# A change to a kernel

A Trainium2 kernel in raw Bass. Each change is traced through the code before it is run; then its result is given, and at the end why.

## The inputs

From the reference program:

~~~python
D_MODEL = 1024
BATCH = 1
SEQ = 512
DEPTH = 2
PLE_DIM = 256
Q_BLOCK = 128
RNN_WIDTH = 512
RNN_BLOCKS = 8
CONV_WIDTH = 4
LRU_C = 8.0
DSA_HEADS = 8
DSA_HEAD_DIM = 64
IDX_HEADS = 4
IDX_DIM = 64
DSA_TOPK_MAX = 256
MLA_HEADS = 16
MLA_Q_LORA = 512
MLA_KV_LORA = 256
MLA_NOPE = 64
MLA_ROPE = 32
MLA_V = 64
ROPE_BASE = 10000.0
D_FF = 4 * D_MODEL
DN_ALPHA = (2 * DEPTH) ** 0.25
DN_BETA = (8 * DEPTH) ** -0.25
LN_EPS = 1e-5
RMS_EPS = 1e-6
N_EVEN = (DEPTH + 1) // 2
N_ODD = DEPTH // 2
EVEN_SPLITS = (RNN_WIDTH, RNN_WIDTH, DSA_HEADS * DSA_HEAD_DIM, DSA_HEAD_DIM, DSA_HEAD_DIM,
               IDX_HEADS * IDX_DIM, IDX_DIM, IDX_HEADS)
EVEN_IN = sum(EVEN_SPLITS)
EVEN_MIX = RNN_WIDTH + DSA_HEADS * DSA_HEAD_DIM
MLA_DOWN = MLA_Q_LORA + MLA_KV_LORA + MLA_ROPE
MLA_MIX = MLA_HEADS * MLA_V
CTX_LEN = 256
GRID_W = 64
BLOCK = 128
WINDOW = 128
EPS = 1e-6
N_MOD = 6
D_FF_2 = 4 * D_MODEL
A_HEADS = 4
A_HEAD_DIM = D_MODEL // 8
A_WIDTH = A_HEADS * A_HEAD_DIM
B_HEADS = 8
def setup_inputs(seed=0):
    out = dict(first_inputs(seed))
    for name, value in second_inputs(seed + 1).items():
        if name != "x":
            out[name + "_2"] = value
    return out
def setup_inputs(seed=0):
    import zlib
    import numpy as np
    out = dict(_drawn_inputs(seed))
    spreads = {}
    factors = {'hy_conv_b': 6.707,
     'hy_ga_b': 8.0,
     'hy_gx_b': 8.0,
     'mla_q_norm': 8.0,
     'mla_kv_norm': 8.0,
     'norm1_g_2': 3.348,
     'mlstm_norm_g_2': 8.0,
     'swa_q_norm_g_2': 8.0,
     'swa_k_norm_g_2': 8.0,
     'swa_sink_2': 8.0,
     'c_q_norm_g_2': 8.0,
     'c_k_norm_g_2': 8.0}
    for name, (base, spread) in spreads.items():
        noise = np.random.default_rng([zlib.crc32(name.encode()), seed]).standard_normal(out[name].shape)
        drawn = base * np.exp(spread * noise) if base else spread * noise
        out[name] = __import__('jax').numpy.asarray(drawn.astype(out[name].dtype))
    for name, factor in factors.items():
        out[name] = (out[name] * factor).astype(out[name].dtype)
    return out
~~~

## The kernel

This version passes the check below. Parts that the changes do not touch are left out, as marked.

~~~python
from contextlib import ExitStack
import concourse.bass as bass
from concourse import mybir
F32 = mybir.dt.float32
ALU = mybir.AluOpType
ACT = mybir.ActivationFunctionType
AX = mybir.AxisListType
P = 128
D = 1024
KD = D // P
LAT, CTX = 512, 256
TOK = LAT + CTX
LT, CT = LAT // P, CTX // P
ALPHA = (2 * 2) ** 0.25
LN_EPS, RMS_EPS = 1e-5, 1e-6
NEG = -1e30
TAKEN = -3e38
RNN = 512
RC = RNN // P
DSA_H, DSA_D, TOPK = 8, 64, 128
IDX_H, IDX_D = 4, 64
MLA_H, NOPE, ROPE, MLA_V = 16, 64, 32, 64
QL, KVL = 512, 256
A_H = 4
B_H, B_KV, B_D = 8, 2, 64
C_H, C_KV = 8, 2
N_MOD = 6
FF = 4 * D
GROUPS = 4
CW = 512
NW = 2
WORK = 30200
CONST_SIZES = [("ident", P), ("ones", P), ("ones64", P), ("rot64", P), ("rot128", P), ("after", P), ("before", P),
               ("dist", LAT), ("pick", 4 * P), ("cosB", LAT), ("sinB", LAT), ("cosC", LAT), ("sinC", LAT),
               ("cosM", LAT), ("sinM", LAT), ("eps", 2)]
CONST = {}
# ... lines 37 to 40 left out
NCONST = _at
ROW_SIZES = [("ln1_g", 16), ("ln1_b", 16), ("ln2_g", 16), ("ln2_b", 16), ("conv_w", 16), ("conv_b", 4), ("ga_b", 4),
# ... lines 43 to 45 left out
ROW = {}
# ... lines 47 to 50 left out
NROW = _at
assert ROW["norm1"] == P and NROW == 2 * P
PLAN_A = [("hy_xr", 4), ("hy_yr", 4), ("hy_q", 4), ("hy_ki", 4), ("hy_v", 1), ("hy_gate", 8), ("idx", 6),
          ("dsa", 4 * DSA_H), ("hy_out", 8), ("ln_m0", 1), ("ln_v0", 1), ("ple_g0", 8), ("ple_p0", 8), ("mlp0", 64),
          ("ln_m1", 1), ("ln_v1", 1),
          ("mla_cq", 4), ("mla_kv", 2), ("mla_kr", 1), ("mla_s", 2), ("uq", 12), ("ukv", 16),
          ("mla", 4 * MLA_H), ("mla_out", 8), ("ln_m2", 1), ("ln_v2", 1), ("ple_g1", 8), ("ple_p1", 8),
          ("mlp1", 64), ("ln_m3", 1), ("ln_v3", 1),
          ("ada", 24),
          ("rms0", 1), ("ab_q", 4), ("ab_k", 4), ("ab_v", 6), ("ab_o", 4), ("ab_qb", 4), ("ab_kb", 2), ("ab_vb", 1),
          ("ab_g", 4), ("ab_n", 6), ("ab_r", 6), ("carry", 1), ("lstm", 48), ("swa", LT * B_H), ("swc", CT * B_H),
          ("ab_out", 8), ("rms1", 1), ("mlp2", 64),
          ("rms2", 1), ("c_q", 8), ("c_k", 2), ("c_v", 2), ("c_n", 10), ("c_r", 10), ("cat", LT * C_H), ("c_out", 8),
          ("rms3", 1), ("mlp3", 64)]
PLAN_B = [("load", 17), ("dsa", 4 * DSA_H), ("dsa_o", 4), ("mla", 4 * MLA_H), ("mla_o", 8), ("ka", 6), ("cols", 1),
          ("lstm", 48), ("hs", 8), ("swa", 6 * B_H), ("swa_o", 4), ("swc", CT * B_H), ("swc_o", 4),
          ("cat", 2 * LT * C_H), ("cat_o", 8), ("out", 8)]
def bases(plan):
    at, base = 0, {}
    for name, n in plan:
        base[name] = at
        at += n
    return base
BASE_A, BASE_B = bases(PLAN_A), bases(PLAN_B)
def build(nc, d, consts, out):
    with ExitStack() as ctx:
        def sb(name, shape):
            return ctx.enter_context(nc.sbuf_tensor(name, shape, F32))
        def sem(name):
            return ctx.enter_context(nc.semaphore(name))
# ... lines 81 to 85 left out
        mod = sb("mod", [P, 2, N_MOD * KD, 2])
        wbuf = sb("wbuf", [P, NW, 8, CW])
        work = sb("work", [P, WORK])
        psA = ctx.enter_context(nc.psum_tensor("psA", [P, 2, 1024], F32))
        psB = ctx.enter_context(nc.psum_tensor("psB", [P, 2, 512], F32))
        psO = ctx.enter_context(nc.psum_tensor("psO", [P, 1024], F32))
        C = {name: const[:, a:b] for name, (a, b) in CONST.items()}
        ident, ones = C["ident"], C["ones"]
        eps_ln, eps_rms = C["eps"][:, 0:1], C["eps"][:, 1:2]
        def vec(name, j):
            return vecT[:, ROW[name] + j:ROW[name] + j + 1]
        cursor = [0]
        def area(*shape, at=None):
            if at is not None:
                cursor[0] = at
            n = 1
            for s in shape:
                n *= s
            v = work[:, cursor[0]:cursor[0] + n]
            cursor[0] += n
            assert cursor[0] <= WORK, cursor[0]
            if len(shape) == 2:
                return v.rearrange("p (a b) -> p a b", b=shape[1])
            if len(shape) == 3:
                return v.rearrange("p (a b c) -> p a b c", b=shape[1], c=shape[2])
            if len(shape) == 4:
                return v.rearrange("p (a b c e) -> p a b c e", b=shape[1], c=shape[2], e=shape[3])
            return v
        xn, cn, pn, rows = area(LT, D, at=0), area(CT, D), area(2, LT, 256), area(2, P)
        hT, acc, gT = area(KD, TOK, at=0), area(KD, TOK), area(KD, TOK)
        nrm, rstd = area(TOK), area(TOK)
        xpad = area(RC, LAT + 3, at=0)
        xc, yg, qT = area(RC, LAT), area(RC, LAT), area(RC, LAT)
        kT, iqT, ikT, vN, iw = area(LAT), area(2, LAT), area(LAT), area(LT, DSA_D), area(LT, IDX_H)
        gr, gi, t2, mixT0 = area(RC, LAT), area(RC, LAT), area(RC, LAT), area(KD, LAT)
        isc, relu, pens = area(LAT), area(2, LAT), area(4, LAT)
        prob0, turn0, biasb = area(2, LAT), area(LAT), area(2, LAT)
        gw = area(2, RC, P)
        on0 = gr
        lru = area(RC, LAT, at=0)
        qf, kf, vM = area(MLA_H, LAT, at=0), area(MLA_H, LAT), area(LT, MLA_H * MLA_V)
        cqT, ckvT, sq1, rs1 = area(4, LAT), area(2, LAT), area(4, LAT), area(2, LAT)
        rt, krt = area(2, LAT), area(2, LAT)
        on1 = area(LT, D, at=2 * MLA_H * LAT + LT * D)
        prob1, turn1 = area(2, LAT), area(LAT)
        mixT1 = area(KD, LAT, at=0)
        mixT2 = area(KD, TOK, at=0)
        qkb = area(6, TOK)
        vb = area(6, P)
        stage2 = cursor[0]
        qaT, kaT, kaN = area(A_H, TOK), area(A_H, TOK), area(6, A_H * P)
# ... lines 137 to 139 left out
        hs = area(6, A_H, P, at=late)
        R0, R1, R2, R3 = area(2, TOK, at=0), area(2, TOK), area(2, TOK), area(2, TOK)
        sqb, rsb, rtb = area(TOK, at=0), area(TOK), area(LAT)
        Cn = area(2, A_H, P + 1, at=0)
        lw = area(2, 4, P + 1)
        row_out = [R1, gF, R2, R0, R3]
        prob2, turn2 = area(2, 640, at=stage2), area(2, 512)
        on2 = area(LT, 512)
        mixT3 = area(KD, LAT, at=0)
        qC = area(KD, LAT, at=KD * TOK)
        kC, vC = area(C_KV, TOK), area(6, 256)
        sqc, rsc, rtc = area(TOK), area(TOK), area(LAT)
        prob3, turn3, on3 = area(2, TOK), area(2, 512), area(LT, D)
        const_in, rows_in, x_in, p_in, bias_in = (sem(n) for n in
                                                 ("const_in", "rows_in", "x_in", "p_in", "bias_in"))
        gates_in = sem("gates_in")
        a_ready, a_free = [sem(f"a_ready{i}") for i in range(2)], [sem(f"a_free{i}") for i in range(2)]
        b_ready, b_free = [sem(f"b_ready{i}") for i in range(2)], [sem(f"b_free{i}") for i in range(2)]
        w_landed = [sem(f"w_landed{i}") for i in range(NW)]
# ... lines 159 to 161 left out
        S = {n: sem(n) for n in (
# ... lines 163 to 166 left out
        def A(stage, j):
            n = BASE_A[stage] + j
            return n % 2, n // 2
        def B(stage, j):
            n = BASE_B[stage] + j
            return n % 2, n // 2
        def get_a(eng, stage, j, more=0):
            s, c = A(stage, j)
            eng.wait_ge(a_ready[s], more + (c + 1))
            return psA[:, s, :], a_free[s]
        def get_b(eng, stage, j):
            s, c = B(stage, j)
            eng.wait_ge(b_ready[s], c + 1)
            return psB[:, s, :], b_free[s]
        def emptied(eng, stage, j):
            s, c = A(stage, j)
            eng.wait_ge(a_free[s], c + 1)
        def turned(eng, stage, j):
            s, c = B(stage, j)
            eng.wait_ge(b_free[s], c + 1)
        met = {}
        def meet(eng):
            met[eng.engine] = met.get(eng.engine, 0) + 1
            eng.drain().then_inc(stage_over, 1)
            eng.wait_ge(stage_over, 4 * met[eng.engine])
        def tile_cols(w, a, b, kt=KD):
            return w[:, a:b].rearrange("(k p) c -> p k c", p=P), kt, b - a
        chunks = []
        def chunk(stage, last, *copies):
            slot, pairs = wbuf[:, len(chunks) % NW], []
            for col, src, kt, cols, *pitch in copies:
                if isinstance(cols, int):
                    pairs.append((slot[:, 0:kt, col:col + cols], src))
                else:
                    pitch = pitch[0] if pitch else cols[1]
                    for k in range(kt):
                        dst = slot[:, k, :].rearrange("p (h c) -> p h c", c=pitch)
                        h0, c0 = col // pitch, col % pitch
                        pairs.append((dst[:, h0:h0 + cols[0], c0:c0 + cols[1]], src[:, k]))
            chunks.append((stage, last, pairs))
        def mlp_chunks(name):
            for n in range(4 * GROUPS):
                chunks.append((name, (name, 16 * (n // 4) + 4 * (n % 4) + 3), None))
# ... lines 210 to 216 left out
        def out_chunks(stage, w):
            for c in range(2):
                chunk(stage, (stage, 4 * c + 3), (0, *tile_cols(w, c * 512, c * 512 + 512)))
        def ple_chunks(l):
            for c in range(2):
                chunk(f"ple{l}", (f"ple_g{l}", 4 * c + 3), (0, *tile_cols(d["ple_w_gate"][l], c * 512, c * 512 + 512)))
            for c in range(2):
                chunk(f"ple{l}", (f"ple_p{l}", 4 * c + 3),
                      (0, *tile_cols(d["ple_w_proj"][l], c * 512, c * 512 + 512, 2)))
        out_chunks("hy_out", d["hy_w_out"][0])
        ple_chunks(0)
        mlp_chunks("mlp0")
        w = d["mla_w_down"][0]
        chunk("mla", ("mla_cq", 3), (0, *tile_cols(w, 0, 512)))
        chunk("mla", ("mla_kr", 0), (0, *tile_cols(w, 512, 800)), (288, *tile_cols(w, 784, 800)),
              (304, *tile_cols(w, 768, 784)))
        w = d["mla_w_uq"][0]
        def head_cols(w, kt, h0, width, a, b):
            v = w.rearrange("(k p) (h c) -> p k h c", p=P, c=width)[:, :, h0:h0 + 4, a:b]
            return v, kt, (4, b - a)
        for c in range(4):
            chunk("uq", ("uq", 3 * c + 2), (0, *head_cols(w, 4, 4 * c, 96, 0, 64)),
                  (256, *head_cols(w, 4, 4 * c, 96, 64, 96)), (384, *head_cols(w, 4, 4 * c, 96, 80, 96), 32),
                  (400, *head_cols(w, 4, 4 * c, 96, 64, 80), 32))
        w = d["mla_w_ukv"][0]
        for c in range(4):
            chunk("ukv", ("ukv", 4 * c + 3), (0, *head_cols(w, 2, 4 * c, 128, 0, 64)),
                  (256, *head_cols(w, 2, 4 * c, 128, 64, 128)))
        out_chunks("mla_out", d["mla_w_out"][0])
        ple_chunks(1)
        mlp_chunks("mlp1")
        for l in range(2):
            for c in range(12):
                chunk("ada", ("ada", 12 * l + c), (0, *tile_cols(d["ada_w_2"][l], c * 512, c * 512 + 512)))
        w = d["ab_w_in_2"][0]
        for c, name in enumerate(("ab_q", "ab_k", "ab_v", "ab_o")):
            chunk("ab", (name, 5 if name == "ab_v" else 3), (0, *tile_cols(w, c * 512, c * 512 + 512)))
        chunk("ab", ("ab_qb", 3), (0, *tile_cols(w, 2064, 2576)))
        chunk("ab", ("ab_g", 3), (0, *tile_cols(w, 2576, 2640)), (64, *tile_cols(w, 2576, 2640)),
              (128, *tile_cols(w, 2640, 2704)), (192, *tile_cols(w, 2640, 2704)),
# ... lines 257 to 265 left out
        first_chunk, landed = {}, []
        count = [0] * NW
        for n, (stage, _, copies) in enumerate(chunks):
# ... lines 269 to 271 left out
        MLP = {"mlp0": (d["mlp_w1"][0], d["mlp_w2"][0]), "mlp1": (d["mlp_w1"][1], d["mlp_w2"][1]),
               "mlp2": (d["mlp_w1_2"][0], d["mlp_w2_2"][0]), "mlp3": (d["mlp_w1_2"][1], d["mlp_w2_2"][1])}
        def weights(pe, stage, j, more=0):
            n = first_chunk[stage] + j
            pe.wait_ge(w_landed[n % NW], more + landed[n])
            return wbuf[:, n % NW]
        def dsa_logits(qt, h):
            r = slice(64 * (h % 2), 64 * (h % 2) + 64)
            return [(0, (qt + 1) * P, [(qT[r, h // 2, qt * P:qt * P + P], kT[r, 0:(qt + 1) * P])])]
        def mla_logits(qt, h):
            r = slice(0, NOPE + ROPE)
            return [(0, (qt + 1) * P, [(qf[r, h, qt * P:qt * P + P], kf[r, h, 0:(qt + 1) * P])])]
        def window(qt):
            return list(range(max(qt - 1, 0), min(qt + 2, LT)))
        def swa_logits(qt, h, lat=True):
            r = slice(64 * (h % 2), 64 * (h % 2) + 64)
            kv = 4 + h // (B_H // B_KV)
            q = qkb[r, h // 2, (0 if lat else LAT) + qt * P:(0 if lat else LAT) + qt * P + P]
            parts = [(0, CTX, [(q, qkb[r, kv, LAT:TOK])])]
            if lat:
                for i, b in enumerate(window(qt)):
                    parts.append((CTX + i * P, CTX + i * P + P, [(q, qkb[r, kv, b * P:b * P + P])]))
            return parts
        def swa_masks(qt, h):
            m = []
            for i, b in enumerate(window(qt)):
                if b != qt:
                    m.append((CTX + i * P, CTX + i * P + P, C["after"] if b < qt else C["before"]))
            return m
        def cat_logits(qt, h):
            q, kv = qC[:, h, qt * P:qt * P + P], h // (C_H // C_KV)
            return [(0, LAT, [(q, kC[:, kv, 0:LAT])]), (LAT, TOK, [(q, kC[:, kv, LAT:TOK])])]
        def swa_v(lat):
            def v(qt, kb, h):
                t = LT + kb if kb < CT else window(qt)[kb - CT]
                kv = h // (B_H // B_KV)
                return vb[:, t, kv * B_D:kv * B_D + B_D]
            return v
        diag = C["before"]
        ATT = {
            "dsa": dict(H=DSA_H, QT=LT, dv=DSA_D, nkb=lambda qt: qt + 1, logits=dsa_logits,
                        masks=lambda qt, h: [(0, (qt + 1) * P, biasb[:, h % 2, 0:(qt + 1) * P])],
                        v=lambda qt, kb, h: vN[:, kb, :], prob=prob0, turn=turn0, onat=on0, sink=False),
            "mla": dict(H=MLA_H, QT=LT, dv=MLA_V, nkb=lambda qt: qt + 1, logits=mla_logits,
                        masks=lambda qt, h: [(qt * P, qt * P + P, diag)],
                        v=lambda qt, kb, h: vM[:, kb, h * MLA_V:h * MLA_V + MLA_V], prob=prob1, turn=turn1, onat=on1,
                        sink=False),
            "swa": dict(H=B_H, QT=LT, dv=B_D, nkb=lambda qt: CT + len(window(qt)), logits=swa_logits, masks=swa_masks,
                        v=swa_v(True), prob=prob2, turn=turn2.rearrange("p a b -> p (a b)"), onat=on2, sink=True),
            "swc": dict(H=B_H, QT=CT, dv=B_D, nkb=lambda qt: CT, logits=lambda qt, h: swa_logits(qt, h, False),
                        masks=lambda qt, h: [], v=swa_v(False), prob=prob2,
                        turn=turn2.rearrange("p a b -> p (a b)"), onat=on2, sink=True),
            "cat": dict(H=C_H, QT=LT, dv=P, nkb=lambda qt: 6, logits=cat_logits, masks=lambda qt, h: [],
                        v=lambda qt, kb, h: vC[:, kb, (h // 4) * P:(h // 4) * P + P], prob=prob3,
                        turn=turn3.rearrange("p a b -> p (a b)"), onat=on3, sink=False),
        }
        n_o = {"dsa": 0, "mla": 4, "swa": 8, "swc": 12, "cat": 14}
        nmax, rsum, rinv, sink, sarg = small[:, 0:64], small[:, 64:128], small[:, 128:192], small[:, 192:200], small[:, 200:232]
        sp4, lz, ls, ls2, lacc = (small[:, 232 + 4 * i:236 + 4 * i] for i in range(5))
        m8 = small[:, 252:260]
        silu = small[:, 260:276]
# ... lines 333 to 338 left out
        crow = small[0:4, 614:626].rearrange("p (a b) -> p a b", b=6)
        den = small[:, 626:628]
        nsink = small[:, 630:638]
        bq8, cq8 = small[:, 638:639], small[:, 639:640]
        ln_squares = [KD * i for i in range(4)]
        rms_squares = [4 * KD + KD * i for i in range(4)]
        def turned_groups(name, qt):
            n = ATT[name]["nkb"](qt)
            return [range(g, min(g + 4, n)) for g in range(0, n, 4)]
        def units(name):
            s, at, r = ATT[name], 0, []
            for qt in range(s["QT"]):
                for h in range(s["H"]):
                    r.append((len(r), qt, h, at))
                    at += len(turned_groups(name, qt))
            return r
        def rows_of(ap):
            return ap.rearrange("(c p) -> c p", p=P)
        ROW_SRC = [("ln1_g", 0, rows_of(d["ln1_g"][0])), ("ln1_g", 8, rows_of(d["ln1_g"][1])),
# ... lines 358 to 370 left out
        ROWS_IN = 16 * (len(ROW_SRC) + 4)
        GATES_IN = 16 * 4
        BIAS_IN = 16 * 5
        LSTM_ORDER = [[4, 5, 0, 1, 2, 3], [5, 4, 3, 2, 1, 0]]
# ... lines 375 to 378 left out
            def used(n, more=0):
                if n >= NW:
                    s, c = A(*chunks[n - NW][1])
                    sp.wait_ge(a_ready[s], more + (c + 1))
# ... lines 383 to 393 left out
                def group(i, n0, more):
                    for c in range(4):
                        if c < 2:
                            src = w1[:, :, bass.ds(i * 1024 + c * CW, CW)]
                        else:
                            src = w2[bass.ds(i * 1024, 1024), (c - 2) * CW:(c - 1) * CW].rearrange("(k p) c -> p k c", p=P)
                        used(n0 + c, more)
                        sp.dma_start(wbuf[:, (n0 + c) % NW, :, :], src).then_inc(w_landed[(n0 + c) % NW], 16)
# ... lines 402 to 409 left out
        def _(pe):
            def product(stage, j, parts, more=0):
                s, c = A(stage, j)
                if c > 0:
                    pe.wait_ge(a_free[s], more + c)
                for a, b, pairs in parts:
                    m = 1
                    for e in pairs[0][0].shape[1:]:
                        m *= e
                    for i, (l, r) in enumerate(pairs):
                        ins = pe.matmul(psA[0:m, s, a:b], l, r, start=(i == 0), stop=(i == len(pairs) - 1))
                ins.then_inc(a_ready[s], 1)
            def turn(stage, j, parts):
                s, c = B(stage, j)
                if c > 0:
                    pe.wait_ge(b_free[s], c)
                for col, src in parts:
                    k, m = src.shape[0], src.shape[1]
                    ins = pe.transpose(psB[0:m, s, col:col + k], src, ident[0:k, 0:k])
                ins.then_inc(b_ready[s], 1)
            def features(w, col, rhs, n, kt=KD, m=P):
                return [(a, b, [(w[:, k, col:col + m], rhs[:, k, a:b]) for k in range(kt)])
                        for a, b in ((0, min(n, 512)), (512, n)) if b > a]
            def tokens(w, a, b, lhs, t, at, kt=KD):
                return (at, at + b - a, [(lhs[:, k, t * P:t * P + P], w[:, k, a:b]) for k in range(kt)])
            def linear(stage, chunk_stage, c0, rhs, n, nchunks=2, kt=KD):
                for c in range(nchunks):
                    w = weights(pe, chunk_stage, c0 + c)
                    for m in range(4):
                        product(stage, 4 * c + m, features(w, m * P, rhs, n, kt))
            def attention(name):
                s = ATT[name]
                us = units(name)
                def tail(u, qt, h, b0):
                    emptied(pe, name, u)
                    for g, kbs in enumerate(turned_groups(name, qt)):
                        turn(name, b0 + g, [((kb - kbs[0]) * P, s["prob"][:, u % 2, kb * P:kb * P + P]) for kb in kbs])
                    for g in range(len(turned_groups(name, qt))):
                        turned(pe, name, b0 + g)
                    n = n_o[name] + qt
                    if h == 0 and n > 0:
                        pe.wait_ge(o_free, n)
                    nkb = s["nkb"](qt)
                    for kb in range(nkb):
                        ins = pe.matmul(psO[:, h * s["dv"]:(h + 1) * s["dv"]], s["turn"][:, kb * P:kb * P + P],
                                        s["v"](qt, kb, h), start=(kb == 0), stop=(kb == nkb - 1))
                    if h == s["H"] - 1:
                        ins.then_inc(o_ready, 1)
                for u, qt, h, b0 in us:
                    product(name, u, s["logits"](qt, h))
                    if u >= 1:
                        tail(*us[u - 1])
                tail(*us[-1])
                pe.wait_ge(S["onat_set"], n_o[name] + s["QT"])
                width = s["H"] * s["dv"] // P
                for t in range(width):
                    turn(name + "_o", t, [(qt * P, s["onat"][:, qt, t * P:t * P + P]) for qt in range(s["QT"])])
            def layer_norm(i, x, n=LAT):
                product(f"ln_m{i}", 0, [(0, n, [(ones, x[:, k, 0:n]) for k in range(KD)])])
                pe.wait_ge(S["squared"], ln_squares[i] + KD)
                product(f"ln_v{i}", 0, [(0, n, [(ones, gT[:, k, 0:n]) for k in range(KD)])])
            def rms(i, n):
                pe.wait_ge(S["squared"], rms_squares[i] + KD)
                product(f"rms{i}", 0, [(a, b, [(ones, gT[:, k, a:b]) for k in range(KD)])
                                       for a, b in ((0, 512), (512, n)) if b > a])
            def mlp(name, index, n):
                with pe.Fori(0, GROUPS) as i:
                    for c in range(2):
                        w = weights(pe, name, c, i * 32)
                        for m in range(4):
                            product(name, 4 * c + m, features(w, m * P, hT, n), i * 8)
                    pe.wait_ge(S["hidden_set"], i * 8 + (32 * index + 8))
                    for c in range(2):
                        w = weights(pe, name, 2 + c, i * 32)
                        for m in range(4):
                            product(name, 8 + 4 * c + m, features(w, m * P, gT, n), i * 8)
            def ple(l):
                linear(f"ple_g{l}", f"ple{l}", 0, hT, LAT)
                linear(f"ple_p{l}", f"ple{l}", 2, pT[:, l], LAT, kt=2)
# ... lines 489 to 566 left out
            meet(pe)
            ple(1)
            meet(pe)
            mlp("mlp1", 1, LAT)
            meet(pe)
            layer_norm(3, acc)
            meet(pe)
            for l in range(2):
                for c in range(12):
                    w = weights(pe, "ada", 12 * l + c)
                    product("ada", 12 * l + c, [
                        (2 * m, 2 * m + 2, [(w[:, k, m * P:m * P + P], silu[:, 2 * k:2 * k + 2]) for k in range(KD)])
                        for m in range(4)])
            meet(pe)
            rms(0, TOK)
            meet(pe)
            linear("ab_q", "ab", 0, hT, TOK, 1)
            linear("ab_k", "ab", 1, hT, TOK, 1)
            w = weights(pe, "ab", 2)
# ... lines 586 to 611 left out
            def lstm_out(u):
                j, dr, h = lstm_units[u]
                t = LSTM_ORDER[dr][j]
                pe.wait_ge(S["score_set"], u + 1)
                pe.wait_ge(S["kw_set"], u + 1)
                s, c = B("lstm", u)
                pe.wait_ge(b_free[s], c)
                pe.matmul(psB[:, s, 0:P + 1], lw[:, u % 2, 1, 0:P], vaN[:, t, h, :], start=True, stop=True)
                pe.matmul(psB[:, s, 256:256 + P + 1], lw[:, u % 2, 2, 0:P], vaN[:, t, h, :],
                          start=True, stop=True).then_inc(b_ready[s], 1)
# ... lines 622 to 677 left out
        def _(act):
            def f(out, in_, func, **kw):
                return nc.scalar.activation(out, in_, func, **kw)
# ... lines 681 to 693 left out
            for dst, g in ((bI[:, 0:1], 0), (bI[:, 1:2], 2), (bF[:, 0:1], 1), (bF[:, 1:2], 3)):
                act.dma_start(dst, gb[g]).then_inc(bias_in, 16)
            act.dma_start(sink, d["swa_sink_2"][0:1, :].to_broadcast([P, B_H])).then_inc(bias_in, 16)
            meet(act)
            def attention(name, dst):
                s = ATT[name]
                us = units(name)
                def evacuate(u, qt, h, b0):
                    for g, kbs in enumerate(turned_groups(name, qt)):
                        ps, free = get_b(act, name, b0 + g)
                        f(s["turn"][:, kbs[0] * P:(kbs[-1] + 1) * P], ps[:, 0:len(kbs) * P], ACT.Copy).then_inc(free, 1)
                for u, qt, h, b0 in us:
                    c, n = qt * s["H"] + h, s["nkb"](qt) * P
                    act.wait_ge(S[name + "_max"], u + 1)
                    if s["sink"]:
                        f(sarg[:, c:c + 1], sink[:, h:h + 1], ACT.Exp, bias=nmax[:, c:c + 1])
                    slot, _ = A(name, u)
                    f(s["prob"][:, u % 2, 0:n], psA[:, slot, 0:n], ACT.Exp, bias=nmax[:, c:c + 1],
                      accum_out=rsum[:, c:c + 1]).then_inc(a_free[slot], 1)
                    if u >= 1:
                        evacuate(*us[u - 1])
                evacuate(*us[-1])
                for t in range(s["H"] * s["dv"] // P):
                    ps, free = get_b(act, name + "_o", t)
                    f(dst(t), ps[:, 0:s["QT"] * P], ACT.Copy).then_inc(free, 1)
            def root(stage, j, dst, n, width, eps, cols=None):
                ps, free = get_a(act, stage, j)
                f(dst, ps[:, 0:n], ACT.Sqrt, scale=1.0 / width, bias=eps).then_inc(free, 1)
            def layer_norm(i, x, n=LAT):
                for k in range(KD):
                    act.wait_ge(S["centered"], KD * i + k + 1)
                    f(gT[:, k, 0:n], x[:, k, 0:n], ACT.Square).then_inc(S["squared"], 1)
                root(f"ln_v{i}", 0, rstd[:, 0:n], n, D, eps_ln)
            def rms(i, n):
                for k in range(KD):
                    f(gT[:, k, 0:n], xT[:, k, 0:n], ACT.Square).then_inc(S["squared"], 1)
                root(f"rms{i}", 0, rstd[:, 0:n], n, D, eps_rms)
            def ple(l):
                for j in range(KD):
                    ps, free = get_a(act, f"ple_g{l}", j)
                    f(gT[:, j, 0:LAT], ps[:, 0:LAT], ACT.Sigmoid).then_inc(free, 1)
            def mlp(name, n):
                with act.Fori(0, GROUPS) as i:
                    for j in range(8):
                        ps, free = get_a(act, name, j, i * 8)
                        f(gT[:, j, 0:n], ps[:, 0:n], ACT.Relu).then_inc(free, 1)
                        act.drain()
                        f(gT[:, j, 0:n], gT[:, j, 0:n], ACT.Square).then_inc(S["hidden_set"], 1)
# ... lines 742 to 799 left out
            for c in range(4):
                for m in range(2):
                    ps, free = get_a(act, "uq", 3 * c + m)
                    h = 4 * c + 2 * m
                    f(qf[0:64, h, :], ps[0:64, 0:LAT], ACT.Copy, scale=scale)
                    f(qf[0:64, h + 1, :], ps[64:128, 0:LAT], ACT.Copy, scale=scale).then_inc(free, 1)
                act.wait_ge(S["rot_set"], c + 1)
                for e in range(4):
                    ins = f(qf[64:96, 4 * c + e, :], rt[32 * e:32 * e + 32, 0, :], ACT.Copy, scale=scale)
                ins.then_inc(S["rot_used"], 1)
            for c in range(4):
                for m in range(2):
                    ps, free = get_a(act, "ukv", 4 * c + m)
                    h = 4 * c + 2 * m
                    f(kf[0:64, h, :], ps[0:64, 0:LAT], ACT.Copy)
                    f(kf[0:64, h + 1, :], ps[64:128, 0:LAT], ACT.Copy).then_inc(free, 1)
            meet(act)
            attention("mla", lambda t: mixT1[:, t, :])
# ... lines 818 to 820 left out
            meet(act)
            ple(1)
            meet(act)
            mlp("mlp1", LAT)
            meet(act)
            layer_norm(3, acc)
            meet(act)
            meet(act)
            rms(0, TOK)
            meet(act)
            for m in range(4):
                ps, free = get_a(act, "ab_q", m)
                f(qaT[:, m, :], ps[:, 0:TOK], ACT.Copy).then_inc(free, 1)
            for m in range(4):
                ps, free = get_a(act, "ab_k", m)
                f(kaT[:, m, :], ps[:, 0:TOK], ACT.Copy, scale=P ** -0.5).then_inc(free, 1)
            for m in range(4):
                ps, free = get_a(act, "ab_o", m)
# ... lines 839 to 849 left out
            for t in range(6):
                ps, free = get_b(act, "ka", t)
                f(kaN[:, t, :], ps[:, 0:512], ACT.Copy).then_inc(free, 1)
            def head_norms(stage, first, n, tile, sq, rs, width, cols):
                for m in range(n):
                    if m >= 1:
                        act.wait_ge(S["rope_raw"], first + m)
                    f(sq[:, 0:cols(m)], tile(m), ACT.Square).then_inc(S["head_sq"], 1)
                    root(stage, m, rs[:, 0:cols(m)], cols(m), width, eps_rms)
# ... lines 859 to 954 left out
        def _(v):
# ... lines 956 to 972 left out
            def attention(name):
                s = ATT[name]
                def finish(qt):
                    n = n_o[name] + qt
                    H, dv = s["H"], s["dv"]
                    c = slice(qt * H, qt * H + H)
                    v.wait_ge(o_ready, n + 1)
                    if s["sink"]:
                        tt(rsum[:, c], rsum[:, c], sarg[:, c], ALU.add)
                        v.drain()
                    nc.vector.reciprocal(rinv[:, c], rsum[:, c])
                    v.drain()
                    for h in range(H):
                        ins = ts(s["onat"][:, qt, h * dv:h * dv + dv], psO[:, h * dv:h * dv + dv],
                                 rinv[:, qt * H + h:qt * H + h + 1], None, ALU.mult)
                    ins.then_inc(o_free, 1)
                    v.drain().then_inc(S["onat_set"], 1)
                for u, qt, h, _ in units(name):
                    c, n = qt * s["H"] + h, s["nkb"](qt) * P
                    ps, _ = get_a(v, name, u)
                    if name == "dsa":
                        v.wait_ge(S["bias_set"], u + 1)
                    ins = None
                    for a, b, m in s["masks"](qt, h):
                        ins = tt(ps[:, a:b], ps[:, a:b], m, ALU.add)
                    if ins is not None:
                        if name == "dsa":
                            ins.then_inc(S["bias_used"], 1)
                        v.drain()
                    ins = nc.vector.tensor_reduce(nmax[:, c:c + 1], ps[:, 0:n], AX.X, ALU.max, negate=True)
                    if s["sink"]:
                        v.drain()
                        ins = tt(nmax[:, c:c + 1], nmax[:, c:c + 1], nsink[:, h:h + 1], ALU.min)
                    ins.then_inc(S[name + "_max"], 1)
                    if h == 0 and qt > 0:
                        finish(qt - 1)
                finish(s["QT"] - 1)
            def layer_norm(i, x, gain, bias, j0, dst, n=LAT):
                ps, free = get_a(v, f"ln_m{i}", 0)
                ts(nrm[:, 0:n], ps[:, 0:n], 1.0 / D, None, ALU.mult).then_inc(free, 1)
                v.drain()
                for k in range(KD):
                    tt(x[:, k, 0:n], x[:, k, 0:n], nrm[:, 0:n], ALU.subtract).then_inc(S["centered"], 1)
                emptied(v, f"ln_v{i}", 0)
                nc.vector.reciprocal(rstd[:, 0:n], rstd[:, 0:n])
                v.drain()
                for k in range(KD):
                    stt(dst[:, k, 0:n], x[:, k, 0:n], vec(gain, j0 + k), rstd[:, 0:n], ALU.mult, ALU.mult)
                v.drain()
                for k in range(KD):
                    ts(dst[:, k, 0:n], dst[:, k, 0:n], vec(bias, j0 + k), None, ALU.add)
            def rms(i, layer, norm, first, n):
                for k in range(KD):
                    ts(aff[:, k, :], mod[:, layer, (first + 1) * KD + k, :], 1.0, vec(norm, 8 * layer + k),
                       ALU.add, ALU.mult)
                emptied(v, f"rms{i}", 0)
                nc.vector.reciprocal(rstd[:, 0:n], rstd[:, 0:n])
                v.drain()
                spans = [(0, LAT, 0)] + ([(LAT, n, 1)] if n > LAT else [])
                for k in range(KD):
                    for a, b, e in spans:
                        stt(hT[:, k, a:b], xT[:, k, a:b], aff[:, k, e:e + 1], rstd[:, a:b], ALU.mult, ALU.mult)
                v.drain()
                for k in range(KD):
                    for a, b, e in spans:
                        ts(hT[:, k, a:b], hT[:, k, a:b], mod[:, layer, first * KD + k, e:e + 1], None, ALU.add)
            def residual(stage):
                for m in range(KD):
                    ps, free = get_a(v, stage, m)
                    stt(xT[:, m, 0:LAT], xT[:, m, 0:LAT], ALPHA, ps[:, 0:LAT], ALU.mult, ALU.add).then_inc(free, 1)
            def gated(stage, layer, n):
                spans = [(0, LAT, 0)] + ([(LAT, n, 1)] if n > LAT else [])
                for m in range(KD):
                    ps, free = get_a(v, stage, m)
                    for a, b, e in spans:
                        ins = stt(xT[:, m, a:b], ps[:, a:b], mod[:, layer, 2 * KD + m, e:e + 1], xT[:, m, a:b],
                                  ALU.mult, ALU.add)
                    ins.then_inc(free, 1)
            def ple(l):
                emptied(v, f"ple_g{l}", 7)
                for j in range(KD):
                    ps, free = get_a(v, f"ple_p{l}", j)
                    tt(acc[:, j, 0:LAT], gT[:, j, 0:LAT], ps[:, 0:LAT], ALU.mult).then_inc(free, 1)
                v.drain()
                for j in range(KD):
                    stt(acc[:, j, 0:LAT], hT[:, j, 0:LAT], ALPHA, acc[:, j, 0:LAT], ALU.mult, ALU.add)
            def mlp(name, n):
                with v.Fori(0, GROUPS) as i:
                    for j in range(8):
                        ps, free = get_a(v, name, 8 + j, i * 8)
                        tt(acc[:, j, 0:n], acc[:, j, 0:n], ps[:, 0:n], ALU.add).then_inc(free, 1)
                    v.drain()
            def mlp_residual(layer, n):
                v.drain()
                for k in range(KD):
                    for a, b, e in [(0, LAT, 0)] + ([(LAT, n, 1)] if n > LAT else []):
                        stt(xT[:, k, a:b], acc[:, k, a:b], mod[:, layer, 5 * KD + k, e:e + 1], xT[:, k, a:b],
                            ALU.mult, ALU.add)
# ... lines 1071 to 1201 left out
            ple(1)
            meet(v)
            mlp("mlp1", LAT)
            meet(v)
            layer_norm(3, acc, "ln2_g", "ln2_b", 8, xT)
            meet(v)
            for l in range(2):
                for c in range(12):
                    ps, free = get_a(v, "ada", 12 * l + c)
                    for m in range(4):
                        ins = ts(mod[:, l, 4 * c + m, :], ps[:, 2 * m:2 * m + 2], vec("ada_b", 48 * l + 4 * c + m),
                                 None, ALU.add)
                    ins.then_inc(free, 1)
            meet(v)
            rms(0, 0, "norm1", 0, TOK)
            meet(v)
            nc.vector.memset(vaN[:, :, :, P:P + 1], 1.0)
            for t in range(6):
                ps, free = get_a(v, "ab_v", t)
                nc.vector.tensor_copy(vaN[:, t, :, 0:P], ps[:, 0:512].rearrange("p (h c) -> p h c", h=A_H)).then_inc(free, 1)
# ... lines 1222 to 1226 left out
            meet(v)
            def head_norms(norm_stage, rope_stage, first, n, tile, rs, tmp, gain, cos, sin):
                for m in range(n):
                    emptied(v, norm_stage, m)
# ... lines 1231 to 1288 left out
            def lstm_score(u):
                j, dr, h = lstm_units[u]
                ps, free = get_a(v, "lstm", u)
                v.wait_ge(S["exp_arg"], u + 1)
                if u >= 2:
                    s, c = B("lstm", u - 2)
                    v.wait_ge(b_ready[s], c + 1)
                tt(lw[:, u % 2, 1, 0:P], ps[:, 0:P], lw[:, u % 2, 0, 0:P], ALU.mult).then_inc(S["score_set"], 1)
                t = LSTM_ORDER[dr][j]
                ts(lw[:, u % 2, 3, :], ps[:, 512:512 + P + 1], gcol[:, 0, 6 * dr + t, h:h + 1], None,
                   ALU.mult).then_inc(free, 1)
# ... lines 1300 to 1372 left out
                    ps, free = get_b(v, "out", 2 * t + e)
                    nc.vector.tensor_copy(xn[:, t, 512 * e:512 * e + 512], ps).then_inc(free, 1)
            v.drain().then_inc(out_set, 1)
            meet(v)
        assert len(set(met.values())) == 1, met
LRU_HALF = 8.0 / 2
PRE_LSTM, POST_LSTM = 20, 16
def host_constants():
    import numpy as np
    c = np.zeros((P, NCONST), np.float32)
    def put(name, a):
        lo, hi = CONST[name]
        c[:a.shape[0], lo:hi] = a
    i = np.arange(P)
    put("ident", np.eye(P))
    put("ones", np.ones((P, P)))
    put("ones64", (i[:, None] // 64 == i[None] // 64) * 1.0)
    for name, w in (("rot64", 64), ("rot128", 128)):
        r = np.zeros((P, P))
        for o in range(P):
            b, e = o // w * w, o % w
            if e < w // 2:
                r[b + e + w // 2, o] = -1
            else:
                r[b + e - w // 2, o] = 1
        put(name, r)
    put("after", np.where(i[:, None] <= i[None], 0.0, NEG))
    put("before", np.where(i[:, None] >= i[None], 0.0, NEG))
    put("dist", (LAT - P + i[:, None] - np.arange(LAT)[None]) * 1.0)
    pick = np.zeros((4, 4, P))
    for h in range(4):
        pick[h, h] = 1
    put("pick", pick.reshape(4, 4 * P))
    f = np.float32
    def axial(dim):
        rows = LAT // 64
        row = np.repeat(np.arange(rows), 64).astype(f)
        col = np.tile(np.arange(64), rows).astype(f)
        n = dim // 4
        inv = f(10000.0) ** (-np.arange(n, dtype=f) / f(n))
        ang = np.concatenate([row[:, None] * inv, col[:, None] * inv], -1)
        return np.cos(ang).T, np.sin(ang).T
    for name, dim in (("B", 64), ("C", 128)):
        cs, sn = axial(dim)
        put("cos" + name, np.tile(cs, (P // (dim // 2), 1)))
        put("sin" + name, np.tile(sn, (P // (dim // 2), 1)))
    freq = f(10000.0) ** (-np.arange(0, ROPE, 2, dtype=f) / f(ROPE))
    ang = (np.arange(LAT, dtype=f)[:, None] * freq[None]).T
    cs, sn = np.cos(ang), np.sin(ang)
    put("cosM", np.tile(np.concatenate([cs, cs]), (4, 1)))
    put("sinM", np.tile(np.concatenate([-sn, sn]), (4, 1)))
    put("eps", np.tile(np.array([[LN_EPS, RMS_EPS]]), (P, 1)))
    return c
_INS = ["x", "p", "ln1_g", "ln1_b", "ln2_g", "ln2_b", "mlp_w1", "mlp_w2", "ple_w_proj", "ple_w_gate", "hy_w_in",
# ... lines 1427 to 1431 left out
def kernel(**inputs):
# ... lines 1433 to 1438 left out
    for name in _INS:
        a = _np.ascontiguousarray(inputs[name])
        arrays[f"in_{name}_dram"] = a
        args[name] = nc.dram_tensor(f"in_{name}_dram", a.shape, _mybir.dt.from_np(a.dtype), kind="ExternalInput").ap()
    c = host_constants()
    arrays["shape_constants_dram"] = c
    consts = nc.dram_tensor("shape_constants_dram", c.shape, _mybir.dt.float32, kind="ExternalInput").ap()
    out = nc.dram_tensor("out_0_dram", (1, LAT, D), _mybir.dt.float32, kind="ExternalOutput").ap()
# ... lines 1447 to 1450 left out
~~~

## The check

Each version is built for the chip and then run in the instruction-level simulator with its race detector on. The run must end, and the outputs must be finite and agree with the reference within bounds. A version can fail by a data race, a semaphore race, a deadlock, NaN or inf, wrong values, a read of memory that it has not written, or a refusal by the build. The simulator fills memory that was never written with NaN and refuses most reads of bytes that still belong to an earlier tile. The race detector takes semaphore waits and drains, with what follows from them, as order. Queue order serves between TensorE's matmuls and transposes, except in the row-tile case below; on another engine it does not order a compute instruction's write after an earlier compute instruction's read, whatever the distance. It also counts as data races, when nothing orders them, two engines on one PSUM bank and 32-partition quadrant, reads included; two matmuls from different row tiles of one tiling mode into one bank and quadrant; and two Pool instructions in which different Q7 cores both read or both write the same 16 partitions, the cores being counted from each operand's start partition. A wait on an engine's compute instruction covers its earlier compute instructions. Most reads of SBUF or PSUM bytes last written under another tensor's name are refused, padding included.

## Change 1, to the kernel above

~~~diff
--- before.py
+++ after.py
@@ -56,7 +56,6 @@
           ("mla_cq", 4), ("mla_kv", 2), ("mla_kr", 1), ("mla_s", 2), ("uq", 12), ("ukv", 16),
           ("mla", 4 * MLA_H), ("mla_out", 8), ("ln_m2", 1), ("ln_v2", 1), ("ple_g1", 8), ("ple_p1", 8),
           ("mlp1", 64), ("ln_m3", 1), ("ln_v3", 1),
-          ("ada", 24),
           ("rms0", 1), ("ab_q", 4), ("ab_k", 4), ("ab_v", 6), ("ab_o", 4), ("ab_qb", 4), ("ab_kb", 2), ("ab_vb", 1),
           ("ab_g", 4), ("ab_n", 6), ("ab_r", 6), ("carry", 1), ("lstm", 48), ("swa", LT * B_H), ("swc", CT * B_H),
           ("ab_out", 8), ("rms1", 1), ("mlp2", 64),
@@ -119,7 +118,7 @@
         kT, iqT, ikT, vN, iw = area(LAT), area(2, LAT), area(LAT), area(LT, DSA_D), area(LT, IDX_H)
         gr, gi, t2, mixT0 = area(RC, LAT), area(RC, LAT), area(RC, LAT), area(KD, LAT)
         isc, relu, pens = area(LAT), area(2, LAT), area(4, LAT)
-        prob0, turn0, biasb = area(2, LAT), area(LAT), area(2, LAT)
+        prob0, turn0, biasb = area(2, LAT), area(2, LAT), area(2, LAT)
         gw = area(2, RC, P)
         on0 = gr
         lru = area(RC, LAT, at=0)
@@ -127,7 +126,7 @@
         cqT, ckvT, sq1, rs1 = area(4, LAT), area(2, LAT), area(4, LAT), area(2, LAT)
         rt, krt = area(2, LAT), area(2, LAT)
         on1 = area(LT, D, at=2 * MLA_H * LAT + LT * D)
-        prob1, turn1 = area(2, LAT), area(LAT)
+        prob1, turn1 = area(2, LAT), area(2, LAT)
         mixT1 = area(KD, LAT, at=0)
         mixT2 = area(KD, TOK, at=0)
         qkb = area(6, TOK)
@@ -143,13 +142,13 @@
         Cn = area(2, A_H, P + 1, at=0)
         lw = area(2, 4, P + 1)
         row_out = [R1, gF, R2, R0, R3]
-        prob2, turn2 = area(2, 640, at=stage2), area(2, 512)
+        prob2, turn2 = area(2, 640, at=stage2), area(2, 640)
         on2 = area(LT, 512)
         mixT3 = area(KD, LAT, at=0)
         qC = area(KD, LAT, at=KD * TOK)
         kC, vC = area(C_KV, TOK), area(6, 256)
         sqc, rsc, rtc = area(TOK), area(TOK), area(LAT)
-        prob3, turn3, on3 = area(2, TOK), area(2, 512), area(LT, D)
+        prob3, turn3, on3 = area(2, TOK), area(2, TOK), area(LT, D)
         const_in, rows_in, x_in, p_in, bias_in = (sem(n) for n in
                                                  ("const_in", "rows_in", "x_in", "p_in", "bias_in"))
         gates_in = sem("gates_in")
@@ -223,6 +222,11 @@
             for c in range(2):
                 chunk(f"ple{l}", (f"ple_p{l}", 4 * c + 3),
                       (0, *tile_cols(d["ple_w_proj"][l], c * 512, c * 512 + 512, 2)))
+        def ada_chunks(stage, first, n):
+            for c in range(first, first + n):
+                l, a = c // 12, c % 12 * CW
+                chunk("ada_" + stage, (stage, 4 * (c - first) + 3), (0, *tile_cols(d["ada_w_2"][l], a, a + CW)))
+        ada_chunks("dsa", 0, LT * DSA_H // 4)
         out_chunks("hy_out", d["hy_w_out"][0])
         ple_chunks(0)
         mlp_chunks("mlp0")
@@ -242,12 +246,10 @@
         for c in range(4):
             chunk("ukv", ("ukv", 4 * c + 3), (0, *head_cols(w, 2, 4 * c, 128, 0, 64)),
                   (256, *head_cols(w, 2, 4 * c, 128, 64, 128)))
+        ada_chunks("mla", LT * DSA_H // 4, LT * MLA_H // 4)
         out_chunks("mla_out", d["mla_w_out"][0])
         ple_chunks(1)
         mlp_chunks("mlp1")
-        for l in range(2):
-            for c in range(12):
-                chunk("ada", ("ada", 12 * l + c), (0, *tile_cols(d["ada_w_2"][l], c * 512, c * 512 + 512)))
         w = d["ab_w_in_2"][0]
         for c, name in enumerate(("ab_q", "ab_k", "ab_v", "ab_o")):
             chunk("ab", (name, 5 if name == "ab_v" else 3), (0, *tile_cols(w, c * 512, c * 512 + 512)))
@@ -317,13 +319,13 @@
                         v=lambda qt, kb, h: vM[:, kb, h * MLA_V:h * MLA_V + MLA_V], prob=prob1, turn=turn1, onat=on1,
                         sink=False),
             "swa": dict(H=B_H, QT=LT, dv=B_D, nkb=lambda qt: CT + len(window(qt)), logits=swa_logits, masks=swa_masks,
-                        v=swa_v(True), prob=prob2, turn=turn2.rearrange("p a b -> p (a b)"), onat=on2, sink=True),
+                        v=swa_v(True), prob=prob2, turn=turn2, onat=on2, sink=True),
             "swc": dict(H=B_H, QT=CT, dv=B_D, nkb=lambda qt: CT, logits=lambda qt, h: swa_logits(qt, h, False),
                         masks=lambda qt, h: [], v=swa_v(False), prob=prob2,
-                        turn=turn2.rearrange("p a b -> p (a b)"), onat=on2, sink=True),
+                        turn=turn2, onat=on2, sink=True),
             "cat": dict(H=C_H, QT=LT, dv=P, nkb=lambda qt: 6, logits=cat_logits, masks=lambda qt, h: [],
                         v=lambda qt, kb, h: vC[:, kb, (h // 4) * P:(h // 4) * P + P], prob=prob3,
-                        turn=turn3.rearrange("p a b -> p (a b)"), onat=on3, sink=False),
+                        turn=turn3, onat=on3, sink=False),
         }
         n_o = {"dsa": 0, "mla": 4, "swa": 8, "swc": 12, "cat": 14}
         nmax, rsum, rinv, sink, sarg = small[:, 0:64], small[:, 64:128], small[:, 128:192], small[:, 192:200], small[:, 200:232]
@@ -342,6 +344,7 @@
         bq8, cq8 = small[:, 638:639], small[:, 639:640]
         ln_squares = [KD * i for i in range(4)]
         rms_squares = [4 * KD + KD * i for i in range(4)]
+        ADA_FIRST = {"dsa": 0, "mla": LT * DSA_H}
         def turned_groups(name, qt):
             n = ATT[name]["nkb"](qt)
             return [range(g, min(g + 4, n)) for g in range(0, n, 4)]
@@ -440,10 +443,14 @@
             def attention(name):
                 s = ATT[name]
                 us = units(name)
-                def tail(u, qt, h, b0):
+                def modulation(u):
+                    w, a = weights(pe, "ada_" + name, u // 4), u % 4 * P
+                    return [(512, 514, [(w[:, k, a:a + P], silu[:, 2 * k:2 * k + 2]) for k in range(KD)])]
+                def turn_probs(u, qt, h, b0):
                     emptied(pe, name, u)
                     for g, kbs in enumerate(turned_groups(name, qt)):
                         turn(name, b0 + g, [((kb - kbs[0]) * P, s["prob"][:, u % 2, kb * P:kb * P + P]) for kb in kbs])
+                def weigh_values(u, qt, h, b0):
                     for g in range(len(turned_groups(name, qt))):
                         turned(pe, name, b0 + g)
                     n = n_o[name] + qt
@@ -451,15 +458,18 @@
                         pe.wait_ge(o_free, n)
                     nkb = s["nkb"](qt)
                     for kb in range(nkb):
-                        ins = pe.matmul(psO[:, h * s["dv"]:(h + 1) * s["dv"]], s["turn"][:, kb * P:kb * P + P],
+                        ins = pe.matmul(psO[:, h * s["dv"]:(h + 1) * s["dv"]], s["turn"][:, u % 2, kb * P:kb * P + P],
                                         s["v"](qt, kb, h), start=(kb == 0), stop=(kb == nkb - 1))
                     if h == s["H"] - 1:
                         ins.then_inc(o_ready, 1)
-                for u, qt, h, b0 in us:
-                    product(name, u, s["logits"](qt, h))
-                    if u >= 1:
-                        tail(*us[u - 1])
-                tail(*us[-1])
+                for step in range(len(us) + 2):
+                    if step < len(us):
+                        u, qt, h, _ = us[step]
+                        product(name, u, s["logits"](qt, h) + (modulation(u) if name in ADA_FIRST else []))
+                    if 0 <= step - 1 < len(us):
+                        turn_probs(*us[step - 1])
+                    if step >= 2:
+                        weigh_values(*us[step - 2])
                 pe.wait_ge(S["onat_set"], n_o[name] + s["QT"])
                 width = s["H"] * s["dv"] // P
                 for t in range(width):
@@ -571,13 +581,6 @@
             meet(pe)
             layer_norm(3, acc)
             meet(pe)
-            for l in range(2):
-                for c in range(12):
-                    w = weights(pe, "ada", 12 * l + c)
-                    product("ada", 12 * l + c, [
-                        (2 * m, 2 * m + 2, [(w[:, k, m * P:m * P + P], silu[:, 2 * k:2 * k + 2]) for k in range(KD)])
-                        for m in range(4)])
-            meet(pe)
             rms(0, TOK)
             meet(pe)
             linear("ab_q", "ab", 0, hT, TOK, 1)
@@ -701,7 +704,7 @@
                 def evacuate(u, qt, h, b0):
                     for g, kbs in enumerate(turned_groups(name, qt)):
                         ps, free = get_b(act, name, b0 + g)
-                        f(s["turn"][:, kbs[0] * P:(kbs[-1] + 1) * P], ps[:, 0:len(kbs) * P], ACT.Copy).then_inc(free, 1)
+                        f(s["turn"][:, u % 2, kbs[0] * P:(kbs[-1] + 1) * P], ps[:, 0:len(kbs) * P], ACT.Copy).then_inc(free, 1)
                 for u, qt, h, b0 in us:
                     c, n = qt * s["H"] + h, s["nkb"](qt) * P
                     act.wait_ge(S[name + "_max"], u + 1)
@@ -825,7 +828,6 @@
             meet(act)
             layer_norm(3, acc)
             meet(act)
-            meet(act)
             rms(0, TOK)
             meet(act)
             for m in range(4):
@@ -992,6 +994,9 @@
                     ps, _ = get_a(v, name, u)
                     if name == "dsa":
                         v.wait_ge(S["bias_set"], u + 1)
+                    if name in ADA_FIRST:
+                        m = ADA_FIRST[name] + u
+                        ts(mod[:, m // 48, m % 48, :], ps[:, 512:514], vec("ada_b", m), None, ALU.add)
                     ins = None
                     for a, b, m in s["masks"](qt, h):
                         ins = tt(ps[:, a:b], ps[:, a:b], m, ALU.add)
@@ -1004,7 +1009,7 @@
                         v.drain()
                         ins = tt(nmax[:, c:c + 1], nmax[:, c:c + 1], nsink[:, h:h + 1], ALU.min)
                     ins.then_inc(S[name + "_max"], 1)
-                    if h == 0 and qt > 0:
+                    if h == 1 and qt > 0:
                         finish(qt - 1)
                 finish(s["QT"] - 1)
             def layer_norm(i, x, gain, bias, j0, dst, n=LAT):
@@ -1205,14 +1210,6 @@
             meet(v)
             layer_norm(3, acc, "ln2_g", "ln2_b", 8, xT)
             meet(v)
-            for l in range(2):
-                for c in range(12):
-                    ps, free = get_a(v, "ada", 12 * l + c)
-                    for m in range(4):
-                        ins = ts(mod[:, l, 4 * c + m, :], ps[:, 2 * m:2 * m + 2], vec("ada_b", 48 * l + 4 * c + m),
-                                 None, ALU.add)
-                    ins.then_inc(free, 1)
-            meet(v)
             rms(0, 0, "norm1", 0, TOK)
             meet(v)
             nc.vector.memset(vaN[:, :, :, P:P + 1], 1.0)
@@ -1376,7 +1373,7 @@
             meet(v)
         assert len(set(met.values())) == 1, met
 LRU_HALF = 8.0 / 2
-PRE_LSTM, POST_LSTM = 20, 16
+PRE_LSTM, POST_LSTM = 19, 16
 def host_constants():
     import numpy as np
     c = np.zeros((P, NCONST), np.float32)
~~~

### Trace

1. Hunks in order.
 - PLAN_A loses ("ada", 24), so psA turns after ln_v3 are renumbered.
 - turn0 and turn1 become (2, LAT), turn2 (2, 640), turn3 (2, TOK), all inside `work`; later areas shift.
 - ada_chunks adds 8 weight chunks before hy_out and 16 before mla_out; the 24 old ones go.
 - ATT passes turn2 and turn3 unflattened. ADA_FIRST is new.
 - PE attention gains modulation (psA columns 512:514) and splits tail into turn_probs and weigh_values, one step apart. The ada loop and its meet go.
 - ACT evacuates into `turn[:, u % 2]`; one empty meet goes.
 - VectorE writes mod inside attention, and finish moves from h == 0 to h == 1. Its ada loop and meet go.
 - PRE_LSTM goes from 20 to 19.

2. Does dropping 24 psA turns upset the counts? 24 is even, so later stages keep their slot and each slot's c falls by 12. The removed code gave 12 a_ready and 12 a_free increments per slot. No increment is orphaned.

3. Meets. PE, ACT and VectorE each lose one, and PRE_LSTM drops by one for a fourth participant whose use of it is left out. `eng.wait_ge(stage_over, 4 * met[eng.engine])` wants four, and `assert len(set(met.values())) == 1, met` guards the equality. Between layer_norm(3) and rms(0) one meet remains, with drains, so the xT written by VectorE is ordered before ACT squares it. The gT and rstd reuse is covered by the same meet.

4. Space in `work`, in elements.
 - First stage: xpad 2060, then 8204 after qT, 10524 after iw, 20764 after mixT0, 24348 after pens, prob0 to 25372, turn0 to 26396, biasb to 27420, gw to 28444. The limit is 30200.
 - MLA: prob1 ends at 25600 and turn1 at 26624. Elements 25600..26624 are exactly rs1, used by the norms before the meet; rt begins at 26624.
 - swa: stage2 is 6144 + 4608 + 768 = 11520; prob2 to 12800, turn2 to 14080, on2 to 16128. That lies over qaT and kaT, LSTM inputs planned before swa. The definition of `late` is left out.
 - cat: prob3 ends at 16896, turn3 at 18432, on3 at 22528. This reaches nrm and rstd, which rms rewrites later.
 Widths fit: swa needs 5 × 128 = 640 and cat 6 × 128 = 768.

5. Weight chunks. ada_dsa chunk c ends with ("dsa", 4c + 3), and unit u uses chunk u // 4, columns `u % 4 * P`. For u = 0, 3, 31 this is chunk 0 column 0, chunk 0 column 384, chunk 7 column 384. For mla u = 63: chunk index 15, c = 23, l = 1, a = 5632, last unit 4·15 + 3 = 63. ADA_FIRST gives m = 32 + 63 = 95, so mod[:, 1, 47], matching l = 1. Chunk order follows the PLAN_A stage order. Could chunk n+2 land early? `used` waits for a_ready of chunk n's last product, which follows every wait on that landing. Insertions of 8 and 16 keep slot parity with NW = 2.

6. PSUM for modulation. A psA slot is 1024 fp32, two banks. dsa and mla logits end at 512 at most, so 512:514 lies in the slot's second bank. The `start=(i == 0)` clear is confined to that bank, as the Trainium skill's PSUM page states for first_mm on a bank. Row tiles: odd dsa heads use rows 64:128 for logits, but slot parity follows head parity, and modulation with K = 128 goes to another bank. Operands are fp32 in SBUF, the output is 128 × 2: legal.

7. Is the 512:514 read ordered against the next write? VectorE waits a_ready, which sits on the last modulation matmul. Its ts precedes the tensor_reduce that increments `S[name + "_max"]`; ACT waits for that before Exp, whose increment is a_free; PE waits a_free in product(u + 2). Closed by `pe.wait_ge(a_free[s], more + c)`. ACT reads only the bank below 512, after VectorE has finished with the slot.

8. silu and vecT. silu is now read at dsa rather than after layer_norm(3). Its writer is left out. The removed region held no ACT work, only `meet(act)`, so the writer is not there; whether it precedes dsa is not printed. ada_b comes through vecT, with rows staged at the load. mod is first written in dsa and mla and first read in the printed VectorE rms, after draining meets.

9. PE pipeline, first trips. Step 0: product 0. Step 1: product 1, turn_probs(0), which waits for Exp 0. Step 2: product 2 (needs Exp 0), turn_probs(1) (needs Exp 1), weigh(0), which needs evacuate(0); ACT runs that after Exp 1. No wait reaches forward. At the end, step N runs turn_probs(N-1) and weigh(N-2); step N+1 runs weigh(N-1), after ACT's final evacuate.

10. Two-group units, swa qt 1 with five blocks. turn_probs(t-1) fills both psB slots and needs the groups of t-2 evacuated; ACT does that after Exp(t-1), which needs only product(t-1). weigh(t-2) then waits for a value turn may already have met; one engine increments b_free in order, so no ambiguity arises.

11. Reuse of `turn[:, u % 2]`. evacuate(u) overwrites what weigh(u-2) read. PE issues weigh(u-2) in step u and turn_probs(u) in step u+1, and evacuate waits on that transpose's b_ready. A wait on a PE compute instruction covers its earlier compute instructions, so the write is ordered. With a single buffer weigh(u-1) would still be pending; the second half holds that data.

12. Reuse of prob. Exp(u) overwrites what turn_probs(u-2) read in step u-1, before product(u). The chain a_ready, VectorE max, ACT wait orders it.

13. Does finish at h == 1 deadlock? With H = 8, qt = 1: VectorE at unit 9 signals max(9), then waits o_ready from weigh(7), in PE step 9. Step 9 needs Exp 7 for product(9), Exp 8 for turn_probs(8), and evacuate(7), run after Exp 8: all available. weigh(8) in step 10 waits o_free, which finish supplies. product(10) and turn_probs(9) need Exp 8 and Exp 9, whose maxima came before finish. For mla, H = 16 moves the unit numbers but not the distances. psO is not rewritten before o_free.

14. finish reads rsum and sarg for qt-1. ACT wrote them before evacuating the last head, PE waited on that through turned, and o_ready passes it on. Current units touch other columns.

15. Forecast. No certain fault appears. The riskiest new access is ACT's write into the two-way turn buffer, closed by get_b's wait on b_ready after weigh(u-2). The remaining doubt is the unprinted place where silu is written. A pass is expected.

Verdict before the run: it passes the check (chance of passing: 83 in 100).

### Result

The version passed the check.

## Why change 1 passed

A near version failed with a data race:

~~~text
RaceCondition: Single-core race (core 0)
READ(wbuf) without proper synchronization with prior op WRITE(wbuf) that updates w_landed1 to 1008, but this READ only waited on w_landed1 >= 992. The prior op is SDMA packets on HWDGE queue of SP (qSPDynamicHW) engines 0,1,2,3,4,5,6,7,8,9,10,11,12,13,14,15 (#124 on engine 0).
Prior Instruction I-239 :  SP DMACopy wait:S[a_ready1]>=94 out=[dt.float32@wbuf_set+4096:[[8192, 128], [512, 8], [1, 512]]] in=[dt.float32@in_ada_w_2_dram_set+4096:[[6144, 128], [786432, 8], [1, 512]]] queue=qSPDynamicHW mode=Copy oob_is_err=True cce_op=AluOpType.bypass single_packet=False ant_dge_precooked=True  update:S[w_landed1]+=16
[cut]
~~~

From that version to this one:

~~~diff
--- before.py
+++ after.py
@@ -226,5 +226,5 @@
             for c in range(first, first + n):
                 l, a = c // 12, c % 12 * CW
-                chunk("ada", (stage, 4 * (c - first) + 3), (0, *tile_cols(d["ada_w_2"][l], a, a + CW)))
+                chunk("ada_" + stage, (stage, 4 * (c - first) + 3), (0, *tile_cols(d["ada_w_2"][l], a, a + CW)))
         ada_chunks("dsa", 0, LT * DSA_H // 4)
         out_chunks("hy_out", d["hy_w_out"][0])
@@ -445,7 +445,5 @@
                 us = units(name)
                 def modulation(u):
-                    m = ADA_FIRST[name] + u
-                    w = wbuf[:, (first_chunk["ada"] + m // 4) % NW] if m % 4 else weights(pe, "ada", m // 4)
-                    a = m % 4 * P
+                    w, a = weights(pe, "ada_" + name, u // 4), u % 4 * P
                     return [(512, 514, [(w[:, k, a:a + P], silu[:, 2 * k:2 * k + 2]) for k in range(KD)])]
                 def turn_probs(u, qt, h, b0):
~~~

The easiest place to break was the weight wait of the "mla" modulation. Its chunks are not contiguous with the "dsa" ones: hy_out 2, ple 4, mlp0 16, mla 2, uq 4 and ukv 4 put 32 chunks between them.

`chunk("ada_" + stage, ...)` and `weights(pe, "ada_" + name, u // 4)` give each part its own start, so `w_landed` is waited to that chunk's own count.

The near version named both "ada". At m = 32, `weights(pe, "ada", m // 4)` asks for the ninth chunk from the first, which is hy_out's first. The gap of 32 is even, so the slot was right but the wait stale.

The message fits. I-239 reads `in_ada_w_2_dram_set+4096`, column 8 × 512, the first "mla" ada chunk. Its `a_ready1>=94` is ("ukv", 11): turn 176 + 11 = 187, slot 1, c = 93. The landing takes w_landed1 to 1008; 992 is likely ukv's last odd-slot wait. The reader is cut; likely it is unit 0's modulation matmul.

The rule comes from the message and the DMA page: a DMA's data has landed only at its full increment.

On a chip. No chip run of this version is shown, and a pass in the simulator leaves that open.

The trace in hindsight. The forecast was right. Step 5 came nearest to the decision: it traced units to chunks and columns correctly, but its landing question covered slot overwriting only. It never compared the `landed[n]` that `weights` waits for with the split stage names, the point on which the near version failed.

Step 4 is false in "nrm and rstd, which rms rewrites later": on3 at 18432..22528 does cover both, but the printed rms writes only rstd. No printed cat-era code reads nrm.

Step 8 rested on the unprinted writer of silu, and step 4 on the unprinted `late`; the pass settles both for the simulator. Steps 9 to 13 recount correctly, except that step 10's "which needs only product(t-1)" is too narrow: Exp also waits on `S[name + "_max"]`, and for head 2 of a later query tile VectorE signals that maximum only after finish. Step 13's distances still rule out a deadlock there.

To carry over. When weight chunks of one stage are split into separated runs of a shared load queue, check that each consumer's index leads to the landing count of its own chunk; a matching slot parity does not show it.
